# Gated delta-net layer with modulation, layer norms and gated feed-forward

A Trainium2 kernel in Tile, and a series of changes to it. Each change is traced through the code, then its result is given.

The kernel forms modulation columns from `c`, builds a scaled and shifted transposed input `hT`, and projects it through `w_in` mostly in groups of 512 columns. Each fp32 operand of a projection is split into a high and a low F32R part, and three matmuls per k-tile accumulate in PSUM. Generator tasks released by `advance` interleave convolution, the triangular solve, the state update and the z gating with the projection matmuls. An output projection, a layer norm, a gated feed-forward and a second layer norm follow. Rotating pool slots tie the buffers together: a tile waits for its tag's slot, and tracked dependencies order every read after its write.

## The inputs

The reference program's inputs, by name, type and shape:

~~~text
x: float32 [1, 256, 2048]
c: float32 [1, 2048]
positions: int32 [1, 256]
mod_w: float32 [1, 2048, 12288]
mod_b: float32 [1, 12288]
ln_g: float32 [1, 2, 2048]
ln_b: float32 [1, 2, 2048]
ffn_w_gu: float32 [1, 2048, 11264]
ffn_w_down: float32 [1, 5632, 2048]
gdn_w_in: float32 [1, 2048, 12352]
gdn_conv_w: float32 [1, 4, 8192]
gdn_a_log: float32 [1, 32]
gdn_dt_bias: float32 [1, 32]
gdn_norm_w: float32 [1, 128]
gdn_w_out: float32 [1, 4096, 2048]
nsa_w_in: float32 [0, 2048, 5168]
nsa_cmp_pe: float32 [0, 2, 32, 128]
nsa_cmp_w1: float32 [0, 2, 4096, 128]
nsa_cmp_w2: float32 [0, 2, 128, 128]
nsa_w_out: float32 [0, 2048, 2048]
~~~

## The kernel

This version passes the check below. Parts that the changes do not touch are left out, as marked.

~~~python
from contextlib import ExitStack, contextmanager
from heapq import heappop, heappush
import concourse.bass as bass
import concourse.tile as tile
from concourse import mybir
from concourse._compat import with_exitstack
F32 = mybir.dt.float32
F32R = mybir.dt.float32r
I32 = mybir.dt.int32
AF = mybir.ActivationFunctionType
OP = mybir.AluOpType
PSUM = bass.MemoryType.PSUM
DRAM = bass.MemoryType.DRAM
D = 2048
S = 256
KT = D // 128
FF = 5632
FT = FF // 128
NQ = 4
ALPHA = 2.0 ** 0.25
LN_EPS = 1e-5
NORM_EPS = 1e-6
QSCALE = 128.0 ** -0.5
@with_exitstack
def gdn_layer_kernel(ctx: ExitStack, tc: tile.TileContext, x, c, mod_w, mod_b, ln_g, ln_b,
                     w_gu, w_down, w_in, conv_w, a_log, dt_bias, norm_w, w_out, out):
    nc = tc.nc
    SPLIT, MOD0, MODEVERY = 10, 30.0, 0.95
    MGAP, CGAP0, CGAP, CSTEP = 1.5, 1.0, 2.0, 2.3
    CONV, PAIR, SILU = 0.2, 0.4, 2.4
    GDN, LAGAP, LA1, LA2, LA3, SOLVE, HOP = 3.0, 0.5, 0.3, 0.6, 1.5, 5.4, 0.6
    ALONE, MACW, ZW, OW = 1.5, 1.0, 0.1, 0.3
    consts = ctx.enter_context(tc.tile_pool(name="consts", bufs=1))
    work = ctx.enter_context(tc.tile_pool(name="work", bufs=2))
    stream = ctx.enter_context(tc.tile_pool(name="stream", bufs=1))
    held = ctx.enter_context(tc.tile_pool(name="held", bufs=1))
    psum = ctx.enter_context(tc.tile_pool(name="psum", bufs=1, space=PSUM))
    dram = ctx.enter_context(tc.tile_pool(name="dram", bufs=2, space=DRAM))
    act = nc.scalar.activation
    tt = nc.vector.tensor_tensor
    ts = nc.vector.tensor_scalar
    stt = nc.vector.scalar_tensor_tensor
    mm = nc.tensor.matmul
    tr = nc.tensor.transpose
    @contextmanager
    def at(p):
        old = tc.cur_priority
        tc.cur_priority = int((p + 200) * 1000)
        yield
        tc.cur_priority = old
    tasks = []
    now = [0.0]
    def spawn(t, gen):
        heappush(tasks, (t, len(seq), gen))
        seq.append(gen)
    seq = []
    def drain(but=None):
        while any(x_[2] is not but for x_ in tasks):
            advance(now[0] + 0.1)
    def advance(t):
        now[0] = t
        while tasks and tasks[0][0] <= t:
            t0, i, gen = heappop(tasks)
            with at(t0):
                d = next(gen, None)
            if d is not None:
                heappush(tasks, (t0 + d, i, gen))
    def pj():
        return psum.tile([128, 512], F32, name="pj", tag="pj", bufs=4)
    def tp():
        return psum.tile([128, 512], F32, name="tp", tag="tp", bufs=2)
    def gd():
        return psum.tile([128, 512], F32, name="gd", tag="gd", bufs=2)
    def f32(t):
        return t.bitcast(F32)
    x2 = x.rearrange("b s d -> (b s) d")
    out2 = out.rearrange("b s d -> (b s) d")
    mod_w2 = mod_w.rearrange("l k n -> (l k) n")
    w_in2 = w_in.rearrange("l k n -> (l k) n")
    w_out2 = w_out.rearrange("l k n -> (l k) n")
    w_gu2 = w_gu.rearrange("l k n -> (l k) n")
    w_down2 = w_down.rearrange("l k n -> (l k) n")
    crow = work.tile([16, 128], F32, name="crow", tag="rows", bufs=2)
    nc.sync.dma_start(crow, c.rearrange("b (k p) -> (b k) p", p=128))
    brow = work.tile([128, 128], F32, name="brow", tag="rows", bufs=2)
    nc.sync.dma_start(brow[:96], mod_b.rearrange("l (j p) -> (l j) p", p=128))
    jp = work.tile([128, 128], I32, name="jp", tag="hf", bufs=2)
    nc.gpsimd.iota(jp, pattern=[[1, 128]], base=0, channel_multiplier=-1)
    ident = consts.tile([128, 128], F32, name="ident")
    ts(ident, jp, 0.0, None, op0=OP.is_equal)
    upper = consts.tile([128, 128], F32, name="upper")
    ts(upper, jp, 0.0, None, op0=OP.is_ge)
    ones = upper[:, 127:128]
    mhalf = consts.tile([128, 16], F32, name="mhalf")
    nc.vector.memset(mhalf, -0.5)
    below = consts.tile([128, 128], F32, name="below")
    ts(below, jp, 0.0, -1e30, op0=OP.is_gt, op1=OP.mult)
    pbit = work.tile([128, 1], I32, name="pbit", tag="gw0", bufs=1)
    nc.gpsimd.iota(pbit, pattern=[[0, 1]], base=0, channel_multiplier=1)
    ts(pbit, pbit, 4, 1, op0=OP.logical_shift_right, op1=OP.bitwise_and)
    parity = consts.tile([128, 2], F32, name="parity")
    nc.vector.tensor_copy(parity[:, 1:2], pbit)
    ts(parity[:, 0:1], parity[:, 1:2], -1.0, 1.0, op0=OP.mult, op1=OP.add)
    csil = crow
    act(csil, crow, AF.Silu)
    p = tp()
    tr(p[:, :16], csil, ident[:16, :16])
    cond = consts.tile([128, 16], F32, name="cond")
    nc.vector.tensor_copy(cond, p[:, :16])
    def columns(src, n, name):
        o = consts.tile([128, n], F32, name=name)
        def steps():
            r = work.tile([128, 128], F32, name="prow", tag="rows", bufs=2)
            nc.gpsimd.dma_start(r[:n], src)
            yield 1.5
            p = tp()
            tr(p[:, :n], r[:n], ident[:n, :n])
            nc.vector.tensor_copy(o, p[:, :n])
        return o, steps()
    p = tp()
    tr(p[:, :96], brow[:96], ident[:96, :96])
    modb = consts.tile([128, 96], F32, name="modb")
    nc.vector.tensor_copy(modb, p[:, :96])
# ... lines 124 to 130 left out
    alogB = consts.tile([128, 32], F32, name="alogB")
    dtB = consts.tile([128, 32], F32, name="dtB")
    def gate_rows():
        nc.gpsimd.dma_start(alogB, a_log.to_broadcast([128, 32]))
        nc.gpsimd.dma_start(dtB, dt_bias.to_broadcast([128, 32]))
        return
        yield
    for t, gen in ((1.0, cw0_), (2.0, cw1_), (4.0, gate_rows()), (16.0, lng_), (18.0, lnb_), (20.0, nwc_)):
        spawn(t, gen)
    xt = [held.tile([128, D], F32, name=f"x{t}", tag=f"o{t}") for t in range(2)]
    pos = [0]
    def wsrc(w, k0, nk, c0, ncol):
        return w[k0 * 128:(k0 + nk) * 128, c0:c0 + ncol].rearrange("(k p) c -> p k c", p=128)
    def load_split(src, shape, n, lead=None):
        a, b = shape
        raw = stream.tile([128, a * b], F32, name="raw", tag="raw", bufs=4)
        with at(n - SPLIT if lead is None else lead):
            nc.sync.dma_start(raw.rearrange("p (a b) -> p a b", a=a), src)
            hi = stream.tile([128, a * b], F32R, name="wh", tag="wh", bufs=4)
            lo = stream.tile([128, a * b], F32R, name="wl", tag="wl", bufs=4)
            act(hi, raw, AF.Copy)
            tt(lo, raw, f32(hi), op=OP.subtract)
        return hi, lo
    class Group:
        def __init__(self, w, c0, hi, lo, nk, done, alloc=pj):
            self.w, self.c0, self.hi, self.lo, self.nk, self.done, self.alloc = w, c0, hi, lo, nk, done, alloc
            self.ps = None
        def chunk(self, k0, lead=None, nk=4, outer=False):
            if self.ps is None:
                self.ps = [self.alloc(), self.alloc()]
            n = pos[0]
            w = [load_split(wsrc(self.w, k0 + 2 * i, 2, self.c0, 512), (2, 512), n + i / 2, lead)
                 for i in range(nk // 2)]
            order = [(kl, t) for kl in range(nk) for t in range(2)]
            if outer or k0 + nk == self.nk:
                order = [(kl, t) for t in range(2) for kl in range(nk)]
            for i, (kl, t) in enumerate(order):
                advance(n + i / 8)
                with at(n + i / 8):
                    k = k0 + kl
                    self.product(self.ps[t], k, t, kl, w, k == 0, k == self.nk - 1)
                    if k == self.nk - 1:
                        self.done(t, self.ps[t])
            pos[0] += nk / 4
        def product(self, ps, k, t, kl, w, start, stop):
            wh, wl = (a[:, (kl % 2) * 512:(kl % 2 + 1) * 512] for a in w[kl // 2])
            sh, sl = self.hi(k, t), self.lo(k, t)
            mm(ps, sh, wh, start=start, stop=False)
            mm(ps, sh, wl, start=False, stop=False)
            mm(ps, sl, wh, start=False, stop=stop)
        def run(self, last=4, first=4):
            self.chunk(0, nk=first, outer=first > 4)
            for k0 in range(first, self.nk - last, 4):
                self.chunk(k0)
            self.chunk(self.nk - last, nk=last)
    class PartGroup(Group):
        def __init__(self, *args, tiles):
            super().__init__(*args)
            self.tiles = tiles
        def chunk(self, k0, lead=None, nk=4):
            n = pos[0]
            ps = [self.alloc(), self.alloc()]
            w = [load_split(wsrc(self.w, k0 + 2 * i, 2, self.c0, 512), (2, 512), n + i / 2, lead)
                 for i in range(nk // 2)]
            for t in range(2):
                for kl in range(nk):
                    i = t * nk + kl
                    advance(n + i * nk / 32)
                    with at(n + i * nk / 32):
                        self.product(ps[t], k0 + kl, t, kl, w, kl == 0, kl == nk - 1)
                with at(n + (t + 1) * nk / 8):
                    if k0 == 0:
                        self.nat = getattr(self, "nat", []) + [self.tiles[t]()]
                        act(self.nat[t], ps[t], AF.Copy)
                    else:
                        tt(self.nat[t], ps[t], self.nat[t], op=OP.add)
                    if k0 + nk == self.nk:
                        self.done(t, None, self.nat[t])
            pos[0] += nk / 4
    sc1 = consts.tile([128, KT], F32, name="sc1")
    sh1 = consts.tile([128, KT], F32, name="sh1")
    sc2 = consts.tile([128, KT], F32, name="sc2")
    sh2 = consts.tile([128, KT], F32, name="sh2")
    ga1 = consts.tile([128, KT], F32, name="ga1")
    ga2 = consts.tile([128, KT], F32, name="ga2")
    def mac(acc, w, k):
        if k == 0:
            return ts(acc, w, cond[:, 0:1], None, op0=OP.mult)
        return stt(acc, w, cond[:, k:k + 1], acc, op0=OP.mult, op1=OP.add)
    def to_columns(p, hw, nb):
        acc = work.tile([128, 256], F32, name="sums", tag="hf", bufs=2)
        act(acc[:, 0:hw], p[:, 0:hw], AF.Copy)
        q = tp()
        for i in range(nb):
            mm(q[:, 4 * i:4 * i + 4], acc[:, i * 128:(i + 1) * 128], ident[:, 0:128:32], start=True, stop=True)
        return q[:, 0:4 * nb].rearrange("p (i j) -> p j i", j=4)
    mod_pairs = mod_w2.rearrange("(k p) (s c) -> p k s c", p=128, c=D)
    def mods_first(k0, nk, tags, t0, gap, by_dve):
        cols, hw = nk * 128, nk * 64
        per = 1024 // cols
        p = tp()
        rest = None
        for u in range(KT // per):
            pool, tag, n = tags[u % len(tags)]
            raw = pool.tile([128, per, 2 * cols], F32, name="mraw0", tag=tag, bufs=n)
            with at(t0 + gap * u):
                for kl in range(per):
                    nc.sync.dma_start(raw[:, kl].rearrange("p (s c) -> p s c", s=2),
                                      mod_pairs[:, per * u + kl, 0:2, k0 * 128:(k0 + nk) * 128])
            with at(t0 + gap * (u + 0.5)):
                for kl in range(per):
                    k = per * u + kl
                    if u in by_dve:
                        if rest is None:
                            rest = work.tile([128, 1024], F32, name="macc", tag="macc", bufs=1)
                            ts(rest[:, 0:2 * cols], raw[:, kl], cond[:, k:k + 1], None, op0=OP.mult)
                        else:
                            stt(rest[:, 0:2 * cols], raw[:, kl], cond[:, k:k + 1], rest[:, 0:2 * cols],
                                op0=OP.mult, op1=OP.add)
                        continue
                    for j in range(4):
                        mm(p[32 * j:32 * j + 32, 0:hw], cond[:, k:k + 1].to_broadcast([128, 32]),
                           raw[:, kl, j * hw:(j + 1) * hw], start=(k == 0), stop=(k == KT - 1))
                if rest is not None and u == max(by_dve) + 1:
                    for j in range(4):
                        mm(p[32 * j:32 * j + 32, 0:hw], ones.to_broadcast([128, 32]),
                           rest[:, j * hw:(j + 1) * hw], start=False, stop=False)
        with at(t0 + gap * (KT // per)):
            qv = to_columns(p, hw, nk // 2)
            def halves(a):
                return a[:, k0:k0 + nk].rearrange("p (h i) -> p h i", h=2)
            stt(halves(sc1), qv[:, 2:4], 1.0, halves(modb[:, 16:32]), op0=OP.add, op1=OP.add)
            tt(halves(sh1), qv[:, 0:2], halves(modb[:, 0:16]), op=OP.add)
    def mods_late(dst, j0, plus, every, pin=False):
        def load(i):
            raw = stream.tile([128, 1024], F32, name="mraw", tag="mraw", bufs=2)
            half, k = divmod(i, KT)
            c0 = j0 * 128 + half * 1024
            nc.sync.dma_start(raw, mod_w2[k * 128:(k + 1) * 128, c0:c0 + 1024])
            return raw
        ahead = [load(0)]
        for i in range(2 * KT):
# ... lines 273 to 275 left out
            if k == 0:
                acc = work.tile([128, 1024], F32, name="macc", tag="macc", bufs=1)
# ... lines 278 to 282 left out
            if k == KT - 1:
                yield MACW
                p = tp()
                for j in range(4):
                    mm(p[32 * j:32 * j + 32, 0:256], ones.to_broadcast([128, 32]), acc[:, j * 256:(j + 1) * 256],
                       start=True, stop=True)
                qv = to_columns(p, 256, 2)
                j = half * 8
                stt(dst[:, j:j + 8].rearrange("p (j i) -> p j i", j=4), qv, plus,
                    modb[:, j0 + j:j0 + j + 8].rearrange("p (j i) -> p j i", j=4), op0=OP.add, op1=OP.add)
    def h_tiles(tags, names):
        r = {}
        for part in range(2):
            for half in range(2):
                r[part, half] = held.tile([128, 8, 256], F32R, name=f"{names}{part}{half}",
                                          tag=tags[2 * part + half])
        return r
    hT = h_tiles(["h0", "h1", "h2", "h3"], "hT")
    def h_hi(k, t):
        return hT[0, k // 8][:, k % 8, t * 128:(t + 1) * 128]
    def h_lo(k, t):
        return hT[1, k // 8][:, k % 8, t * 128:(t + 1) * 128]
    def affine_split(src, dst, k, scale, shift):
        p = tp()
        for kk in range(2):
            for t in range(2):
                tr(p[:, kk * 256 + t * 128:kk * 256 + (t + 1) * 128],
                   src[t][:, (k + kk) * 128:(k + kk + 1) * 128], ident)
        hh = dst[0, k // 8][:, k % 8:k % 8 + 2, :].rearrange("p a b -> p (a b)")
        hl = dst[1, k // 8][:, k % 8:k % 8 + 2, :].rearrange("p a b -> p (a b)")
        hf = work.tile([128, 512], F32, name="hf", tag="hf", bufs=2)
        for kk in range(2):
            sl = slice(kk * 256, (kk + 1) * 256)
            act(hh[:, sl], p[:, sl], AF.Identity, scale=scale[:, k + kk:k + kk + 1], bias=shift[:, k + kk:k + kk + 1])
        for kk in range(2):
            sl = slice(kk * 256, (kk + 1) * 256)
            ts(hf[:, sl], p[:, sl], scale[:, k + kk:k + kk + 1], shift[:, k + kk:k + kk + 1], op0=OP.mult, op1=OP.add)
        tt(hl, hf, f32(hh), op=OP.subtract)
    gp_ctx = tc.tile_pool(name="gdn", bufs=1)
    gp = gp_ctx.__enter__()
    def tap(i, ct):
        half, o = divmod(i, 2)
        return cw[half][:, o * 64 + ct:o * 64 + ct + 1]
    beta = consts.tile([128, 2, 32], F32, name="beta")
    gc = consts.tile([128, 2, 32], F32, name="gc")
    ngc = consts.tile([128, 2, 32], F32, name="ngc")
    egc = consts.tile([128, 32], F32, name="egc")
    negc = consts.tile([128, 32], F32, name="negc")
    XN = gp.tile([64, 16, 64], F32, name="XN", tag="XN", bufs=1)
    nc.gpsimd.memset(XN[0:32, :, 32:64], 0.0)
    kse = consts.tile([128, 32], F32, name="kse")
    def gates(ps):
        bT = work.tile([128, 256], F32, name="bT", tag="hf", bufs=2)
# ... lines 336 to 339 left out
        ba = work.tile([128, 2, 64], F32, name="ba", tag="hf", bufs=2)
        nc.vector.tensor_copy(ba, p[:, 0:128].rearrange("p (a b) -> p a b", a=2))
        nA = work.tile([128, 32], F32, name="nA", tag="gw0", bufs=1)
        act(nA, alogB, AF.Exp)
        e = work.tile([128, 2, 32], F32, name="e", tag="gw1", bufs=1)
# ... lines 345 to 347 left out
        xa = work.tile([128, 2, 32], F32, name="xa", tag="gw2", bufs=1)
        tt(xa, ba[:, :, 32:64], dtB[:, None, :].to_broadcast([128, 2, 32]), op=OP.add)
        ab = work.tile([128, 2, 32], F32, name="ab", tag="gw3", bufs=1)
        stt(ab, xa, -1.0, xa, op0=OP.mult, op1=OP.max)
        en = work.tile([128, 2, 32], F32, name="en", tag="gw1", bufs=1)
        act(en, ab, AF.Exp, scale=-1.0)
        s = work.tile([128, 2, 32], F32, name="s", tag="gw3", bufs=1)
# ... lines 355 to 357 left out
        s2 = work.tile([128, 2, 32], F32, name="s2", tag="gw1", bufs=1)
        tt(s2, s, s, op=OP.mult)
        q = work.tile([128, 2, 32], F32, name="q", tag="gw4", bufs=1)
# ... lines 361 to 378 left out
    def conv_silu(nat, h, ct, dst):
# ... lines 380 to 383 left out
        y = gp.tile([128, 512], F32, name="cy", tag="cy", bufs=3)
# ... lines 385 to 396 left out
    def evac(t, ps):
        n = gp.tile([128, 512], F32, name="nat", tag="nat", bufs=4)
        act(n, ps, AF.Copy)
        return n
    def qk_pair(q, which, nat, h, ss, both):
# ... lines 402 to 404 left out
        if q not in kq:
            kq[q] = gp.tile([128, 4, 2, 256], F32, name="kq", tag="kq", bufs=2)
        if which == 0 and q not in knat:
            knat[q] = gp.tile([128, 4, 128], F32, name="knat", tag="knat", bufs=2)
# ... lines 409 to 421 left out
    def qk_norm(q, which, ss, both):
# ... lines 423 to 425 left out
        r = work.tile([128, 2, 4], F32, name="rn", tag=f"rn{which}", bufs=2)
        nc.gpsimd.tensor_tensor(r.rearrange("p a b -> p (a b)"), ss.rearrange("p a b -> p (a b)"),
                                mhalf[:, 0:8], op=OP.pow)
        r2 = work.tile([128, 2, 4, 2], F32, name="rr", tag=f"rr{which}", bufs=2)
        ts(r2, r[:, :, :, None].to_broadcast([128, 2, 4, 2]), 1.0 if which == 0 else QSCALE, None, op0=OP.mult)
        (rk2 if which == 0 else rq2)[q] = r2.rearrange("p a b c -> p a (b c)")
        if which == 0:
            i2 = work.tile([128, 2, 4, 2], F32, name="ik", tag="ik", bufs=2)
            tt(i2, r2, ss[:, :, :, None].to_broadcast([128, 2, 4, 2]), op=OP.mult)
            ik2[q] = i2.rearrange("p a b c -> p a (b c)")
        return
        yield
    def v_pair(q, half, nat, h):
        ct0 = 32 + q * 8 + half * 4
        vT = yield from conv_silu(nat, h, ct0 + h, None)
        while q not in ik2:
            yield 0.2
        p = tp()
        for c in range(2):
            for i in range(2):
                tr(p[:, c * 256 + i * 128:c * 256 + (i + 1) * 128], vT[:, i, c * 128:(c + 1) * 128], ident)
        hq = half * 4 + h
        for c in range(2):
            for i in range(2):
                act(oq[q][:, c, hq + i, :], p[:, c * 256 + i * 128:c * 256 + (i + 1) * 128], AF.Copy,
                    scale=ik2[q][:, c, hq + i:hq + i + 1])
    def la_task(q, c, g, sc):
        kqq, hv, la = kq[q], q * 8, LA[q]
        s0 = c * 8 + g * 4
        dg = gp.tile([128, 4, 128], F32, name="dg", tag="V", bufs=3)
        for i in range(4):
            h = hv + g * 4 + i
            act(dg[:, i, :], below, AF.Identity, bias=gc[:, c, h:h + 1])
        yield LA1
        pb = gd()
        for i in range(4):
            tr(pb[:, i * 128:(i + 1) * 128], dg[:, i, :], ident)
        dm = gp.tile([128, 4, 128], F32, name="dm", tag="V", bufs=3)
        for i in range(4):
            h = hv + g * 4 + i
            act(dm[:, i, :], pb[:, i * 128:(i + 1) * 128], AF.Exp, bias=ngc[:, c, h:h + 1])
        yield LA2
        pk = gd()
        for n in range(2):
            nn = g * 2 + n
            mm(pk[:, n * 256:(n + 1) * 256], kqq[:, nn, 0, c * 128:(c + 1) * 128],
               kqq[:, nn, :, c * 128:(c + 1) * 128], start=True, stop=True)
        for i in range(4):
            h = g * 4 + i
            src = pk[:, (i // 2) * 256:(i // 2 + 1) * 256].rearrange("p (a b) -> p a b", a=2)
            stt(la[:, s0 + i], src, sc[:, 0, c, h:h + 1], dm[:, i, None, :].to_broadcast([128, 2, 128]),
                op0=OP.mult, op1=OP.mult)
    def solve_task(q):
        la = LA[q]
        diag = gp.tile([128, 16, 32], F32, name="diag", tag="diag", bufs=1)
        for b in range(4):
            sl = slice(32 * b, 32 * b + 32)
            act(diag[sl], la[sl, :, 0, sl], AF.Copy)
        LD = gp.tile([128, 32, 32], F32, name="LD", tag="LD", bufs=1)
        nc.vector.transpose(LD.rearrange("p i (d s) -> p i d s", d=2),
                            diag.rearrange("p s i -> p i s")[:, :, None, :].to_broadcast([128, 32, 2, 16]))
        X = gp.tile([128, 32, 16], F32, name="X", tag="X", bufs=1)
        nc.gpsimd.memset(X, 0.0)
        for d in range(2):
            nc.gpsimd.tensor_copy(X.rearrange("p i c -> p (i c)")[:, 16 * d:512:33],
                                  parity[:, d:d + 1].to_broadcast([128, 16]))
        for j in range(31):
            n, m = 31 - j, j // 2 + 1
            tmp = gp.tile([128, 136], F32, name="tmp", tag="tmp", bufs=1)
            tv = tmp[:, 0:n * m].rearrange("p (a b) -> p a b", a=n)
            tt(tv, LD[:, j + 1:32, j:j + 1].to_broadcast([128, n, m]),
               X[:, j, None, 0:m].to_broadcast([128, n, m]), op=OP.mult)
            tt(X[:, j + 1:32, 0:m], X[:, j + 1:32, 0:m], tv, op=OP.subtract)
        XD = gp.tile([128, 16, 32], F32, name="XD", tag="diag", bufs=1)
        nc.vector.transpose(XD.rearrange("p s (c d) -> p c d s", d=2), X.rearrange("p i c -> p c i"))
        XT = gp.tile([128, 16, 32], F32, name="XT", tag="X", bufs=1)
# ... lines 502 to 513 left out
        nP = gp.tile([128, 16, 32], F32, name="nP", tag="X", bufs=1)
# ... lines 515 to 526 left out
        nP6 = gp.tile([128, 16, 64], F32, name="nP6", tag="LD", bufs=1)
# ... lines 528 to 541 left out
    def state_task(q, g, sc):
        la, kqq, o, hv, om = LA[q], kq[q], oq[q], q * 8, omq[q]
        g4 = slice(g * 4, g * 4 + 4)
        def four(p):
            return p.rearrange("p (a b) -> p a b", a=4)
# ... lines 547 to 549 left out
        V = gp.tile([128, 4, 128], F32, name="V", tag="V", bufs=3)
        Vs = gp.tile([128, 4, 128], F32, name="Vs", tag="V", bufs=3)
# ... lines 552 to 558 left out
        St = gp.tile([128, 4, 128], F32, name="St", tag="St", bufs=1)
# ... lines 560 to 580 left out
        Qs = gp.tile([128, 4, 128], F32, name="Qs", tag="V", bufs=3)
# ... lines 582 to 588 left out
        V2 = gp.tile([128, 4, 128], F32, name="V2", tag="V", bufs=3)
# ... lines 590 to 598 left out
    def gdn(q):
# ... lines 600 to 602 left out
        LA[q] = gp.tile([128, 16, 2, 128], F32, name="LA", tag="LA", bufs=1)
        sc = work.tile([128, 2, 2, 8], F32, name="gsc", tag="gsc", bufs=2)
# ... lines 605 to 612 left out
        omq[q] = work.tile([128, 2, 8], F32, name="om", tag="om", bufs=2)
# ... lines 614 to 618 left out
        f = work.tile([128, 2, 8], F32, name=f"fo{q}", tag=f"fo{q}", bufs=1)
        t = work.tile([128, 2, 8], F32, name="ft", tag="ft", bufs=1)
# ... lines 621 to 627 left out
    def conv_start():
        t = max(now[0] + CONV, conv_free[0])
        conv_free[0] = t + CSTEP
        return t
    def qk_done(q, which):
        nat = []
        def done(t, ps, n=None):
            nat.append(evac(t, ps) if n is None else n)
            if t == 0:
                return
            both = []
            ss = work.tile([128, 2, 4], F32, name="ss", tag="ss", bufs=2)
            t1 = conv_start()
            for h in (0, 2):
                spawn(t1 + PAIR / 2 * h, qk_pair(q, which, nat, h, ss, both))
            spawn(t1 + PAIR + SILU + 0.6, qk_norm(q, which, ss, both))
        return done
    def v_done(q, half):
        nat = []
        def done(t, ps, n=None):
            nat.append(evac(t, ps) if n is None else n)
            if t == 0:
                return
            if q not in oq:
                oq[q] = held.tile([128, 2, 8, 128], F32, name=f"oq{q}", tag=f"o{q}")
            t1 = conv_start()
            for h in (0, 2):
                spawn(t1 + PAIR / 2 * h, v_pair(q, half, nat, h))
            if half == 1:
                spawn(t1 - CONV + GDN, gdn(q))
        return done
    def oT_places():
        for _ in range(2):
            a = gp.tile([128, 2, 2, 512], F32R, name="oTa", tag="kq", bufs=2)
            for i in range(2):
                yield a[:, i, 0], a[:, i, 1]
        a = gp.tile([128, 4, 2, 512], F32R, name="oTb", tag="LA", bufs=1)
        for i in range(4):
            yield a[:, i, 0], a[:, i, 1]
        for tags in ((("knat", 2), ("knat", 2)), (("V", 3), ("V", 3)), (("X", 1), ("diag", 1)), (("V", 3), ("St", 1)),
                     (("cy", 3), ("cy", 3)), (("nat", 4), ("nat", 4)), (("nat", 4), ("nat", 4))):
            yield tuple(gp.tile([128, 512], F32R, name="oTc", tag=t, bufs=n) for t, n in tags)
        a = gp.tile([128, 2, 512], F32R, name="oTd", tag="LD", bufs=1)
# ... lines 671 to 673 left out
    def o_task(k2):
        p = tp()
        for i in range(2):
            q, h = divmod(2 * k2 + i, 8)
            for t in range(2):
                tr(p[:, i * 256 + t * 128:i * 256 + (t + 1) * 128], oq[q][:, t, h, :], ident)
        oT[k2] = tuple(a.rearrange("p (a b) -> p a b", a=2) for a in next(places))
        split_into(*oT[k2], p, nwc)
    z_count = {}
    def z_done(q, half):
# ... lines 684 to 696 left out
        def done(t, ps):
            n = gp.tile([128, 512], F32, name="nat", tag="nat", bufs=4)
            act(n, ps, AF.Silu)
            spawn(now[0] + ZW, apply(t, n))
        return done
    def split_into(hi, lo, src, scale=None):
        sv = src.rearrange("p (a b) -> p a b", a=2)
        if scale is None:
            act(hi, sv, AF.Copy)
            tt(lo, sv, f32(hi), op=OP.subtract)
        else:
            act(hi, sv, AF.Copy, scale=scale)
            stt(lo, sv, scale, f32(hi), op0=OP.mult, op1=OP.subtract)
    def pair_of(store):
        def hi(k, t):
            return store[k // 2][0][:, k % 2, t * 128:(t + 1) * 128]
        def lo(k, t):
            return store[k // 2][1][:, k % 2, t * 128:(t + 1) * 128]
        return hi, lo
    def pair_tiles(pool, tag):
        return tuple(pool.tile([128, 2, 256], F32R, name=f"{tag}{p}", tag=f"{tag}{p}") for p in "hl")
    def gate_row(tag, cols, name):
        row = held.tile([128, D], F32, name=name, tag=tag)
        for g in range(4):
            p = tp()
            for i in range(4):
                k = 4 * g + i
                tr(p[:, i * 128:(i + 1) * 128], cols[:, k:k + 1].to_broadcast([128, 128]), ident)
            act(row[:, g * 512:(g + 1) * 512], p, AF.Copy)
        return row
    def residual(row, g, t, ps, xin, st):
        sl = slice(g * 512, (g + 1) * 512)
        y = work.tile([128, 512], F32, name="ry", tag="hf", bufs=2)
        tt(y, ps, row[:, sl], op=OP.mult)
        stt(xin[t][:, sl], xin[t][:, sl], ALPHA, y, op0=OP.mult, op1=OP.add)
        nc.vector.bn_stats(st[t][:, g, :], xin[t][:, sl])
    def stat_tiles():
        return [work.tile([128, 4, 6], F32, name=f"st{t}", tag=f"st{t}", bufs=1) for t in range(2)]
    def norm_scalars(st, t):
        mv = work.tile([128, 2], F32, name="mv", tag="mv", bufs=2)
        nc.vector.bn_aggr(mv, st[t])
        rs = work.tile([128, 4], F32, name="rs", tag="rs", bufs=2)
        ts(rs[:, 0:1], mv[:, 1:2], LN_EPS, None, op0=OP.add)
        nc.gpsimd.tensor_tensor(rs[:, 1:2], rs[:, 0:1], mhalf[:, 0:1], op=OP.pow)
        stt(rs[:, 2:3], mv[:, 0:1], -1.0, rs[:, 1:2], op0=OP.mult, op1=OP.mult)
        return mv[:, 0:1], rs[:, 1:2], rs[:, 2:3]
    early = [(held, "o2", 1), (held, "o3", 1), (gp, "kq", 2), (gp, "kq", 2), (gp, "LA", 1)]
    def spare(*tags):
        return [lambda tag=tag, n=n: gp.tile([128, 512], F32, name="part", tag=tag, bufs=n) for tag, n in tags]
    def spare2(tag, n):
        both = []
        def half(t):
            if t == 0:
                both.append(gp.tile([128, 2, 512], F32, name="part", tag=tag, bufs=n))
            return both[-1][:, t]
        return [lambda: half(0), lambda: half(1)]
    first = (Group(w_in2, 2048, h_hi, h_lo, KT, qk_done(0, 0)),
             Group(w_in2, 0, h_hi, h_lo, KT, qk_done(0, 1)),
             PartGroup(w_in2, 4096, h_hi, h_lo, KT, v_done(0, 0), gd, tiles=spare(("V", 3), ("V", 3))),
             PartGroup(w_in2, 4608, h_hi, h_lo, KT, v_done(0, 1), gd, tiles=spare(("V", 3), ("X", 1))),
             PartGroup(w_in2, 2560, h_hi, h_lo, KT, qk_done(1, 0), gd, tiles=spare(("diag", 1), ("St", 1))),
             PartGroup(w_in2, 512, h_hi, h_lo, KT, qk_done(1, 1), gd, tiles=spare2("LD", 1)))
    t0 = -100.0
    for k0 in range(0, KT, 4):
        mods_first(k0, 4, early, t0, MGAP, (1, 3, 5) if k0 else ())
        with at(t0 + 8.2 * MGAP):
            for t in range(2):
                nc.sync.dma_start(xt[t][:, k0 * 128:(k0 + 4) * 128],
                                  x2[t * 128:(t + 1) * 128, k0 * 128:(k0 + 4) * 128])
        with at(t0 + 8.2 * MGAP + 0.5):
            for k in range(k0, k0 + 4, 2):
                affine_split(xt, hT, k, sc1, sh1)
        t0 += 8.5 * MGAP
        for i, group in enumerate(first):
            group.chunk(k0, t0 + CGAP0 + CGAP * i)
    n = pos[0]
    ba_w = [load_split(wsrc(w_in2, 8 * i, 8, 12224, 128), (8, 128), n - 1 + i / 2) for i in range(2)]
    with at(n - 4):
        pp = gd()[:, 0:256]
        for k in range(KT):
            wh, wl = (a[:, (k % 8) * 128:(k % 8 + 1) * 128] for a in ba_w[k // 8])
            hh, hl = hT[0, k // 8][:, k % 8, :], hT[1, k // 8][:, k % 8, :]
            mm(pp, wh, hh, start=(k == 0), stop=False)
            mm(pp, wl, hh, start=False, stop=False)
            mm(pp, wh, hl, start=False, stop=(k == KT - 1))
        gates(pp)
    def late_mods():
        yield from mods_late(ga1, 32, 1.0, MODEVERY)
        yield from mods_late(sc2, 64, 1.0, MODEVERY)
        yield from mods_late(sh2, 48, 0.0, MODEVERY)
        tt(A2, lng[:, 0:KT], sc2, op=OP.mult)
        tt(B2, lnb[:, 0:KT], sc2, op=OP.mult)
        tt(B2, B2, sh2, op=OP.add)
    A2 = consts.tile([128, KT], F32, name="A2")
    B2 = consts.tile([128, KT], F32, name="B2")
    mods_gen = late_mods()
    spawn(MOD0, mods_gen)
    def z_group(q, half):
        Group(w_in2, 8192 + q * 1024 + half * 512, h_hi, h_lo, KT, z_done(q, half)).run()
    for q in range(1, NQ):
        if q > 1:
            Group(w_in2, 2048 + q * 512, h_hi, h_lo, KT, qk_done(q, 0)).run()
            Group(w_in2, q * 512, h_hi, h_lo, KT, qk_done(q, 1)).run()
        for half in range(2):
            Group(w_in2, 4096 + q * 1024 + half * 512, h_hi, h_lo, KT, v_done(q, half)).run()
        if q == 1:
            z_group(0, 0)
    for z in range(1, 2 * NQ):
        z_group(z // 2, z % 2)
    z1 = pos[0]
    drain(mods_gen)
    with at(z1 - 2):
        r = [held.tile([128, D], F32, name=f"r{t}", tag=f"h{t}") for t in range(2)]
        for t in range(2):
            nc.gpsimd.dma_start(r[t], x2[t * 128:(t + 1) * 128, :])
        row1 = gate_row("h2", ga1, "ga1row")
        st1 = stat_tiles()
    def out_done(g):
        def done(t, ps):
            with at(now[0] - (40 if g == 3 else 0)):
                residual(row1, g, t, ps, r, st1)
        return done
    for g in range(4):
        Group(w_out2, g * 512, *pair_of(oT), 32, out_done(g)).run(8 if g == 3 else 4)
    gp_ctx.__exit__(None, None, None)
    drain()
    with at(pos[0] - 40):
        h2T = h_tiles(["o0", "o1", "o2", "o3"], "h2T")
        scalars = {}
    def ln1(t, k):
# ... lines 827 to 834 left out
        hf = work.tile([128, 4, 128], F32, name="hf", tag="hf", bufs=2)
# ... lines 836 to 849 left out
    def h2_hi(k, t):
        return h2T[0, k // 8][:, k % 8, t * 128:(t + 1) * 128]
    def h2_lo(k, t):
        return h2T[1, k // 8][:, k % 8, t * 128:(t + 1) * 128]
    NACT, NLATE = 13, 19
    st2 = stat_tiles()
    x1s = dram.tile([2, 128, D], F32, name="x1s", tag="x1s", bufs=1)
    aT, gates_ = {}, {}
    n0 = pos[0]
    with at(n0 + 16):
        for src, op in ((ln_g, OP.mult), (ln_b, OP.add)):
            row = held.tile([128, D], F32, name="lrow", tag="h2")
# ... lines 862 to 868 left out
    ht = [held.tile([128, 8, 256], F32R, name=f"ht{i}", tag=f"h{i}") for i in range(3)]
# ... lines 870 to 875 left out
    with tc.tile_pool(name="ph3", bufs=1, reuse_waits="tile") as p3:
        def gate_done(j):
            def done(t, ps):
                gates_[j, t] = p3.tile([128, 512], F32, name="sg", tag="sg", bufs=2)
                act(gates_[j, t], ps, AF.Silu)
            return done
        nats = {}
        def up_done(j):
            def done(t, ps):
                nats[j, t] = p3.tile([128, 512], F32, name="an", tag="an", bufs=6)
                tt(nats[j, t], ps, gates_[j, t], op=OP.mult)
            return done
        def act_task(key):
            j, i2 = divmod(key, 2)
            p = tp()
            for i in range(2):
                for t in range(2):
                    tr(p[:, i * 256 + t * 128:i * 256 + (t + 1) * 128],
                       nats[j, t][:, (2 * i2 + i) * 128:(2 * i2 + i + 1) * 128], ident)
            aT[key] = late[key] if key >= NACT else pair_tiles(p3, f"aT{key}")
            split_into(*aT[key], p)
            return
            yield
        for j in range(11):
            Group(w_gu2, j * 512, h2_hi, h2_lo, KT, gate_done(j)).run(8 if j == 0 else 4, 8 if j == 0 else 4)
            Group(w_gu2, FF + j * 512, h2_hi, h2_lo, KT, up_done(j)).run()
            if j == 10:
                lt = [held.tile([128, 8, 256], F32R, name=f"lt{i}", tag=f"o{i}") for i in range(2)]
# ... lines 904 to 908 left out
        drain()
        with at(pos[0]):
            for key in range(NLATE, 22):
                for _ in act_task(key):
                    pass
        row2 = gate_row("h3", ga2, "ga2row")
        r2 = [held.tile([128, D], F32, name=f"rr{t}", tag=f"o{2 + t}") for t in range(2)]
        for t in range(2):
            nc.gpsimd.dma_start(r2[t], x1s[t])
        lrow = {}
        def finish(t):
            with at(now[0] - 40):
                mean, rstd, _ = norm_scalars(st2, t)
            for g in range(4):
                sl = slice(g * 512, (g + 1) * 512)
                ot = r2[t][:, sl]
                stt(ot, ot, mean, lrow[0, g], op0=OP.subtract, op1=OP.mult)
                stt(ot, ot, rstd, lrow[1, g], op0=OP.mult, op1=OP.add)
                nc.sync.dma_start(out2[t * 128:(t + 1) * 128, sl], ot)
        def down_done(g):
            def done(t, ps):
                with at(now[0] - (40 if g == 3 else 0)):
                    residual(row2, g, t, ps, r2, st2)
                if g == 3:
                    finish(t)
            return done
        for g in range(4):
            if g == 1:
                for i, src in enumerate((ln_g, ln_b)):
                    for gg in range(4):
                        tag, n = ("sg", 2) if i and gg > 1 else ("an", 6)
                        lrow[i, gg] = p3.tile([128, 512], F32, name=f"l{i}{gg}", tag=tag, bufs=n)
                        nc.gpsimd.dma_start(lrow[i, gg], src[:, 1, gg * 512:(gg + 1) * 512].to_broadcast([128, 512]))
            Group(w_down2, g * 512, *pair_of(aT), FT, down_done(g)).run(8 if g == 3 else 4)
_INS = ['x', 'c', 'mod_w', 'mod_b', 'ln_g', 'ln_b', 'ffn_w_gu', 'ffn_w_down', 'gdn_w_in', 'gdn_conv_w',
        'gdn_a_log', 'gdn_dt_bias', 'gdn_norm_w', 'gdn_w_out']
_OUTS = [((1, S, D), 'float32')]
def kernel(**inputs):
# ... lines 947 to 953 left out
    for name in _INS:
        a = _np.ascontiguousarray(inputs[name])
        arrays[f"in_{name}_dram"] = a
        args.append(nc.dram_tensor(f"in_{name}_dram", a.shape, _mybir.dt.from_np(a.dtype), kind="ExternalInput").ap())
    for i, (shape, dtype) in enumerate(_OUTS):
        dt = _mybir.dt.from_np(_np.dtype(dtype))
        args.append(nc.dram_tensor(f"out_{i}_dram", shape, dt, kind="ExternalOutput").ap())
# ... lines 961 to 966 left out
~~~

## The check

Each version is built for the chip and then run in the instruction-level simulator with its race detector on. The run must end, and the outputs must be finite and agree with the reference within bounds. A version can fail by a data race (a PSUM bank conflict among them), a semaphore race, a deadlock, NaN or inf, wrong values, a read of memory that it has not written, or a refusal by the build. The simulator fills memory that was never written with NaN and refuses most reads of bytes that still belong to an earlier tile. Tile gives a tile its slot at its first write; tiles of one tag take their slots in the order in which the code first writes them, while other ready work may be reordered; a deadlock over slots is found when the kernel is built.

## Change 1, to the kernel above

~~~diff
--- before.py
+++ after.py
@@ -28,7 +28,7 @@
     SPLIT, MOD0, MODEVERY = 10, 30.0, 0.95
     MGAP, CGAP0, CGAP, CSTEP = 1.5, 1.0, 2.0, 2.3
     CONV, PAIR, SILU = 0.2, 0.4, 2.4
-    GDN, LAGAP, LA1, LA2, LA3, SOLVE, HOP = 3.0, 0.5, 0.3, 0.6, 1.5, 5.4, 0.6
+    GDN, LAGAP, LA3, SOLVE, HOP = 3.0, 0.7, 1.5, 5.4, 0.6
     ALONE, MACW, ZW, OW = 1.5, 1.0, 0.1, 0.3
     consts = ctx.enter_context(tc.tile_pool(name="consts", bufs=1))
     work = ctx.enter_context(tc.tile_pool(name="work", bufs=2))
@@ -93,8 +93,6 @@
     ones = upper[:, 127:128]
     mhalf = consts.tile([128, 16], F32, name="mhalf")
     nc.vector.memset(mhalf, -0.5)
-    below = consts.tile([128, 128], F32, name="below")
-    ts(below, jp, 0.0, -1e30, op0=OP.is_gt, op1=OP.mult)
     pbit = work.tile([128, 1], I32, name="pbit", tag="gw0", bufs=1)
     nc.gpsimd.iota(pbit, pattern=[[0, 1]], base=0, channel_multiplier=1)
     ts(pbit, pbit, 4, 1, op0=OP.logical_shift_right, op1=OP.bitwise_and)
@@ -452,29 +450,28 @@
     def la_task(q, c, g, sc):
         kqq, hv, la = kq[q], q * 8, LA[q]
         s0 = c * 8 + g * 4
-        dg = gp.tile([128, 4, 128], F32, name="dg", tag="V", bufs=3)
+        pb = gd()
         for i in range(4):
             h = hv + g * 4 + i
-            act(dg[:, i, :], below, AF.Identity, bias=gc[:, c, h:h + 1])
-        yield LA1
-        pb = gd()
-        for i in range(4):
-            tr(pb[:, i * 128:(i + 1) * 128], dg[:, i, :], ident)
-        dm = gp.tile([128, 4, 128], F32, name="dm", tag="V", bufs=3)
-        for i in range(4):
-            h = hv + g * 4 + i
-            act(dm[:, i, :], pb[:, i * 128:(i + 1) * 128], AF.Exp, bias=ngc[:, c, h:h + 1])
-        yield LA2
+            tr(pb[:, i * 128:(i + 1) * 128], gc[:, c, h:h + 1].to_broadcast([128, 128]), ident)
         pk = gd()
         for n in range(2):
             nn = g * 2 + n
             mm(pk[:, n * 256:(n + 1) * 256], kqq[:, nn, 0, c * 128:(c + 1) * 128],
                kqq[:, nn, :, c * 128:(c + 1) * 128], start=True, stop=True)
+        dm = gp.tile([128, 4, 128], F32, name="dm", tag="V", bufs=3)
+        for i in range(4):
+            h = hv + g * 4 + i
+            act(dm[:, i, :], pb[:, i * 128:(i + 1) * 128], AF.Exp, bias=ngc[:, c, h:h + 1])
+        nc.gpsimd.affine_select(dm, dm, pattern=[[0, 4], [1, 128]], compare_op=OP.is_ge, fill=0.0,
+                                base=0, channel_multiplier=-1)
         for i in range(4):
             h = g * 4 + i
             src = pk[:, (i // 2) * 256:(i // 2 + 1) * 256].rearrange("p (a b) -> p a b", a=2)
             stt(la[:, s0 + i], src, sc[:, 0, c, h:h + 1], dm[:, i, None, :].to_broadcast([128, 2, 128]),
                 op0=OP.mult, op1=OP.mult)
+        return
+        yield
     def solve_task(q):
         la = LA[q]
         diag = gp.tile([128, 16, 32], F32, name="diag", tag="diag", bufs=1)
@@ -918,13 +915,20 @@
         lrow = {}
         def finish(t):
             with at(now[0] - 40):
-                mean, rstd, _ = norm_scalars(st2, t)
-            for g in range(4):
-                sl = slice(g * 512, (g + 1) * 512)
-                ot = r2[t][:, sl]
-                stt(ot, ot, mean, lrow[0, g], op0=OP.subtract, op1=OP.mult)
-                stt(ot, ot, rstd, lrow[1, g], op0=OP.mult, op1=OP.add)
-                nc.sync.dma_start(out2[t * 128:(t + 1) * 128, sl], ot)
+                mean, rstd, shift = norm_scalars(st2, t)
+            shares = ((0, 0, 512, True), (1, 0, 512, True), (2, 0, 512, False), (3, 0, 512, False)) if t == 0 else (
+                (0, 0, 512, True), (1, 0, 512, True), (3, 0, 512, False), (2, 0, 256, True), (2, 256, 512, False))
+            for g, c0, c1, by_dve in shares:
+                ot = r2[t][:, g * 512 + c0:g * 512 + c1]
+                gamma, bias = (lrow[i, g][:, c0:c1] for i in range(2))
+                if by_dve:
+                    stt(ot, ot, mean, gamma, op0=OP.subtract, op1=OP.mult)
+                    stt(ot, ot, rstd, bias, op0=OP.mult, op1=OP.add)
+                else:
+                    act(ot, ot, AF.Identity, scale=rstd, bias=shift)
+                    nc.gpsimd.tensor_tensor(ot, ot, gamma, op=OP.mult)
+                    nc.gpsimd.tensor_tensor(ot, ot, bias, op=OP.add)
+                nc.sync.dma_start(out2[t * 128:(t + 1) * 128, g * 512 + c0:g * 512 + c1], ot)
         def down_done(g):
             def done(t, ps):
                 with at(now[0] - (40 if g == 3 else 0)):
~~~

The change has la_task transpose gc directly, apply Exp, then zero the masked part of dm with affine_select, and shares the final normalization in finish among three engines. Two things are to be checked: whether every element of dm stays finite through Exp and affine_select, and whether the shares in finish cover each output column once with the same scale, shift, gamma and bias.

Transposing `gc[:, c, h:h + 1].to_broadcast([128, 128])` puts gc of token x into column x of every partition of pb. With the bias `ngc[:, c, h:h + 1]`, gc negated, the Exp works on gc[x] − gc[p]. Swapping p and x changes the sign of that exponent, so a kept decay of e^-89 at x > p has a mirror of e^89 at x < p. The fp32 range ends at 3.4e38, which is e^88.7. A log decay of 0.7 per token sums to 88.9 over 127 steps, and the rate from `act(nA, alogB, AF.Exp)` has no bound. `affine_select` runs after the Exp, so the Exp writes infinities into dm where p is large and x small.

In `finish` the shares cover columns 0 to 2048 once for each t, and shift is −mean·rstd, so that place holds.

The select puts 0.0 over the infinities before `stt` reads dm, so no infinity would reach `la`. The check still fails the version on the inf that the Exp produced.

Verdict: it produces NaN or inf.

Result: the version produced NaN or inf.

~~~text
NonfiniteError: dt.float32@gd_2089_set+256:[[512, 128], [1, 128]]_acted has 595 nonfinite elements, 3.631591796875%
~~~

## Change 2, to the kernel above

This one passes the check and is taken as given; a later change starts from it.

~~~diff
--- before.py
+++ after.py
@@ -28,7 +28,7 @@
     SPLIT, MOD0, MODEVERY = 10, 30.0, 0.95
     MGAP, CGAP0, CGAP, CSTEP = 1.5, 1.0, 2.0, 2.3
     CONV, PAIR, SILU = 0.2, 0.4, 2.4
-    GDN, LAGAP, LA1, LA2, LA3, SOLVE, HOP = 3.0, 0.5, 0.3, 0.6, 1.5, 5.4, 0.6
+    GDN, LAGAP, LA3, SOLVE, HOP = 3.0, 0.7, 1.5, 5.4, 0.6
     ALONE, MACW, ZW, OW = 1.5, 1.0, 0.1, 0.3
     consts = ctx.enter_context(tc.tile_pool(name="consts", bufs=1))
     work = ctx.enter_context(tc.tile_pool(name="work", bufs=2))
@@ -93,8 +93,6 @@
     ones = upper[:, 127:128]
     mhalf = consts.tile([128, 16], F32, name="mhalf")
     nc.vector.memset(mhalf, -0.5)
-    below = consts.tile([128, 128], F32, name="below")
-    ts(below, jp, 0.0, -1e30, op0=OP.is_gt, op1=OP.mult)
     pbit = work.tile([128, 1], I32, name="pbit", tag="gw0", bufs=1)
     nc.gpsimd.iota(pbit, pattern=[[0, 1]], base=0, channel_multiplier=1)
     ts(pbit, pbit, 4, 1, op0=OP.logical_shift_right, op1=OP.bitwise_and)
@@ -452,29 +450,29 @@
     def la_task(q, c, g, sc):
         kqq, hv, la = kq[q], q * 8, LA[q]
         s0 = c * 8 + g * 4
-        dg = gp.tile([128, 4, 128], F32, name="dg", tag="V", bufs=3)
+        pb = gd()
         for i in range(4):
             h = hv + g * 4 + i
-            act(dg[:, i, :], below, AF.Identity, bias=gc[:, c, h:h + 1])
-        yield LA1
-        pb = gd()
-        for i in range(4):
-            tr(pb[:, i * 128:(i + 1) * 128], dg[:, i, :], ident)
-        dm = gp.tile([128, 4, 128], F32, name="dm", tag="V", bufs=3)
-        for i in range(4):
-            h = hv + g * 4 + i
-            act(dm[:, i, :], pb[:, i * 128:(i + 1) * 128], AF.Exp, bias=ngc[:, c, h:h + 1])
-        yield LA2
+            tr(pb[:, i * 128:(i + 1) * 128], gc[:, c, h:h + 1].to_broadcast([128, 128]), ident)
         pk = gd()
         for n in range(2):
             nn = g * 2 + n
             mm(pk[:, n * 256:(n + 1) * 256], kqq[:, nn, 0, c * 128:(c + 1) * 128],
                kqq[:, nn, :, c * 128:(c + 1) * 128], start=True, stop=True)
+        dm = gp.tile([128, 4, 128], F32, name="dm", tag="V", bufs=3)
+        act(dm, pb.rearrange("p (a b) -> p a b", a=4), AF.Copy)
+        nc.gpsimd.affine_select(dm, dm, pattern=[[0, 4], [1, 128]], compare_op=OP.is_ge, fill=-1e30,
+                                base=0, channel_multiplier=-1)
+        for i in range(4):
+            h = hv + g * 4 + i
+            act(dm[:, i, :], dm[:, i, :], AF.Exp, bias=ngc[:, c, h:h + 1])
         for i in range(4):
             h = g * 4 + i
             src = pk[:, (i // 2) * 256:(i // 2 + 1) * 256].rearrange("p (a b) -> p a b", a=2)
             stt(la[:, s0 + i], src, sc[:, 0, c, h:h + 1], dm[:, i, None, :].to_broadcast([128, 2, 128]),
                 op0=OP.mult, op1=OP.mult)
+        return
+        yield
     def solve_task(q):
         la = LA[q]
         diag = gp.tile([128, 16, 32], F32, name="diag", tag="diag", bufs=1)
~~~

## Change 3, on top of change 2

~~~diff
--- before.py
+++ after.py
@@ -916,13 +916,20 @@
         lrow = {}
         def finish(t):
             with at(now[0] - 40):
-                mean, rstd, _ = norm_scalars(st2, t)
-            for g in range(4):
-                sl = slice(g * 512, (g + 1) * 512)
-                ot = r2[t][:, sl]
-                stt(ot, ot, mean, lrow[0, g], op0=OP.subtract, op1=OP.mult)
-                stt(ot, ot, rstd, lrow[1, g], op0=OP.mult, op1=OP.add)
-                nc.sync.dma_start(out2[t * 128:(t + 1) * 128, sl], ot)
+                mean, rstd, shift = norm_scalars(st2, t)
+            shares = ((0, 0, 512, True), (1, 0, 512, True), (2, 0, 512, False), (3, 0, 512, False)) if t == 0 else (
+                (0, 0, 512, True), (1, 0, 512, True), (3, 0, 512, False), (2, 0, 256, True), (2, 256, 512, False))
+            for g, c0, c1, by_dve in shares:
+                ot = r2[t][:, g * 512 + c0:g * 512 + c1]
+                gamma, bias = (lrow[i, g][:, c0:c1] for i in range(2))
+                if by_dve:
+                    stt(ot, ot, mean, gamma, op0=OP.subtract, op1=OP.mult)
+                    stt(ot, ot, rstd, bias, op0=OP.mult, op1=OP.add)
+                else:
+                    act(ot, ot, AF.Identity, scale=rstd, bias=shift)
+                    nc.gpsimd.tensor_tensor(ot, ot, gamma, op=OP.mult)
+                    nc.gpsimd.tensor_tensor(ot, ot, bias, op=OP.add)
+                nc.sync.dma_start(out2[t * 128:(t + 1) * 128, g * 512 + c0:g * 512 + c1], ot)
         def down_done(g):
             def done(t, ps):
                 with at(now[0] - (40 if g == 3 else 0)):
~~~

The change divides the final normalization in finish, so that some column ranges stay on the Vector engine and others use an activation followed by two GpSimd tensor_tensor operations. Two things are to be checked: whether scale=rstd with bias=shift, then gamma and bias, equals the two stt steps, and whether the shares cover every column of r2[t] once, with each store following its last write.

`norm_scalars` writes mean into mv, rstd into `rs[:, 1:2]` and mean·(−1)·rstd into `rs[:, 2:3]`, now named shift. The Trainium skill's page "ScalarE: Activation LUTs" gives an activation as func(scale·in + bias), so `act(ot, ot, AF.Identity, scale=rstd, bias=shift)` yields (ot − mean)·rstd. The two GpSimd steps multiply by gamma and add bias. The two `stt` compute ((ot − mean)·gamma)·rstd + bias, the same product with two factors exchanged. Both operands of the GpSimd steps lie in SBUF: `r2` in held and `lrow` in p3.

For t = 0 the shares are g = 0 to 3 with 0 to 512 each, 2048 columns. For t = 1 they are g = 0, 1 and 3 in full, and g = 2 as 0 to 256 and 256 to 512, again 2048 without overlap. gamma and bias take the same c0 and c1 as ot. In each pass the store is the last statement and reads the slice that the second `stt` or the second `tensor_tensor` wrote, so the tracked dependency places it after that write.

Verdict: it passes the check.

Result: the version passed the check.

## Change 4, to the kernel above

~~~diff
--- before.py
+++ after.py
@@ -26,7 +26,7 @@
                      w_gu, w_down, w_in, conv_w, a_log, dt_bias, norm_w, w_out, out):
     nc = tc.nc
     SPLIT, MOD0, MODEVERY = 10, 30.0, 0.95
-    MGAP, CGAP0, CGAP, CSTEP = 1.5, 1.0, 2.0, 2.3
+    MGAP, CLEAD, CSTEP = 1.5, 1.2, 2.3
     CONV, PAIR, SILU = 0.2, 0.4, 2.4
     GDN, LAGAP, LA1, LA2, LA3, SOLVE, HOP = 3.0, 0.5, 0.3, 0.6, 1.5, 5.4, 0.6
     ALONE, MACW, ZW, OW = 1.5, 1.0, 0.1, 0.3
@@ -231,8 +231,7 @@
         p = tp()
         rest = None
         for u in range(KT // per):
-            pool, tag, n = tags[u % len(tags)]
-            raw = pool.tile([128, per, 2 * cols], F32, name="mraw0", tag=tag, bufs=n)
+            raw = tags[u % len(tags)]().rearrange("p (a b) -> p a b", a=per)
             with at(t0 + gap * u):
                 for kl in range(per):
                     nc.sync.dma_start(raw[:, kl].rearrange("p (s c) -> p s c", s=2),
@@ -302,12 +301,14 @@
         return hT[0, k // 8][:, k % 8, t * 128:(t + 1) * 128]
     def h_lo(k, t):
         return hT[1, k // 8][:, k % 8, t * 128:(t + 1) * 128]
-    def affine_split(src, dst, k, scale, shift):
-        p = tp()
+    def transposed(src, k, alloc):
+        p = alloc()
         for kk in range(2):
             for t in range(2):
                 tr(p[:, kk * 256 + t * 128:kk * 256 + (t + 1) * 128],
                    src[t][:, (k + kk) * 128:(k + kk + 1) * 128], ident)
+        return p
+    def affine_split(p, dst, k, scale, shift):
         hh = dst[0, k // 8][:, k % 8:k % 8 + 2, :].rearrange("p a b -> p (a b)")
         hl = dst[1, k // 8][:, k % 8:k % 8 + 2, :].rearrange("p a b -> p (a b)")
         hf = work.tile([128, 512], F32, name="hf", tag="hf", bufs=2)
@@ -740,7 +741,11 @@
         nc.gpsimd.tensor_tensor(rs[:, 1:2], rs[:, 0:1], mhalf[:, 0:1], op=OP.pow)
         stt(rs[:, 2:3], mv[:, 0:1], -1.0, rs[:, 1:2], op0=OP.mult, op1=OP.mult)
         return mv[:, 0:1], rs[:, 1:2], rs[:, 2:3]
-    early = [(held, "o2", 1), (held, "o3", 1), (gp, "kq", 2), (gp, "kq", 2), (gp, "LA", 1)]
+    la0 = gp.tile([128, 2, 2048], F32, name="la0", tag="LA", bufs=1)
+    early = [lambda: held.tile([128, 2048], F32, name="mraw0", tag="o2"),
+             lambda: gp.tile([128, 2048], F32, name="mraw0", tag="kq", bufs=2),
+             lambda: gp.tile([128, 2048], F32, name="mraw0", tag="kq", bufs=2),
+             lambda: la0[:, 0], lambda: la0[:, 1]]
     def spare(*tags):
         return [lambda tag=tag, n=n: gp.tile([128, 512], F32, name="part", tag=tag, bufs=n) for tag, n in tags]
     def spare2(tag, n):
@@ -750,25 +755,38 @@
                 both.append(gp.tile([128, 2, 512], F32, name="part", tag=tag, bufs=n))
             return both[-1][:, t]
         return [lambda: half(0), lambda: half(1)]
+    def spare_v1():
+        both = []
+        def half(t):
+            if t == 0:
+                both.append(held.tile([128, 2, 512], F32, name="part", tag="o3"))
+            return both[0][:, t]
+        return [lambda: half(0), lambda: half(1)]
     first = (Group(w_in2, 2048, h_hi, h_lo, KT, qk_done(0, 0)),
              Group(w_in2, 0, h_hi, h_lo, KT, qk_done(0, 1)),
              PartGroup(w_in2, 4096, h_hi, h_lo, KT, v_done(0, 0), gd, tiles=spare(("V", 3), ("V", 3))),
              PartGroup(w_in2, 4608, h_hi, h_lo, KT, v_done(0, 1), gd, tiles=spare(("V", 3), ("X", 1))),
              PartGroup(w_in2, 2560, h_hi, h_lo, KT, qk_done(1, 0), gd, tiles=spare(("diag", 1), ("St", 1))),
-             PartGroup(w_in2, 512, h_hi, h_lo, KT, qk_done(1, 1), gd, tiles=spare2("LD", 1)))
-    t0 = -100.0
-    for k0 in range(0, KT, 4):
-        mods_first(k0, 4, early, t0, MGAP, (1, 3, 5) if k0 else ())
-        with at(t0 + 8.2 * MGAP):
+             PartGroup(w_in2, 512, h_hi, h_lo, KT, qk_done(1, 1), gd, tiles=spare2("LD", 1)),
+             PartGroup(w_in2, 5120, h_hi, h_lo, KT, v_done(1, 0), gd, tiles=spare_v1()))
+    t0, k0 = -100.0, 0
+    for nk, by_dve in ((2, ()), (2, (1,)), (4, (1, 3, 5)), (4, (1, 3, 5)), (4, (1, 3, 5))):
+        units = KT * nk // 8
+        mods_first(k0, nk, early, t0, MGAP, by_dve)
+        with at(t0 + MGAP * (units - 2 if k0 == 0 else units + 0.2)):
             for t in range(2):
-                nc.sync.dma_start(xt[t][:, k0 * 128:(k0 + 4) * 128],
-                                  x2[t * 128:(t + 1) * 128, k0 * 128:(k0 + 4) * 128])
-        with at(t0 + 8.2 * MGAP + 0.5):
-            for k in range(k0, k0 + 4, 2):
-                affine_split(xt, hT, k, sc1, sh1)
-        t0 += 8.5 * MGAP
+                nc.sync.dma_start(xt[t][:, k0 * 128:(k0 + nk) * 128],
+                                  x2[t * 128:(t + 1) * 128, k0 * 128:(k0 + nk) * 128])
+        for k in range(k0, k0 + nk, 2):
+            with at(t0 + MGAP * (units - 1 if k0 == 0 else units + 0.2) + 0.5):
+                p = transposed(xt, k, tp if k0 else gd)
+            with at(t0 + MGAP * (units + 0.2) + 0.5):
+                affine_split(p, hT, k, sc1, sh1)
+        step = MGAP * (units + 0.5)
+        t0 += step
         for i, group in enumerate(first):
-            group.chunk(k0, t0 + CGAP0 + CGAP * i)
+            group.chunk(k0, t0 - CLEAD + step / 8.5 * i, nk)
+        k0 += nk
     n = pos[0]
     ba_w = [load_split(wsrc(w_in2, 8 * i, 8, 12224, 128), (8, 128), n - 1 + i / 2) for i in range(2)]
     with at(n - 4):
@@ -798,7 +816,8 @@
             Group(w_in2, 2048 + q * 512, h_hi, h_lo, KT, qk_done(q, 0)).run()
             Group(w_in2, q * 512, h_hi, h_lo, KT, qk_done(q, 1)).run()
         for half in range(2):
-            Group(w_in2, 4096 + q * 1024 + half * 512, h_hi, h_lo, KT, v_done(q, half)).run()
+            if q > 1 or half:
+                Group(w_in2, 4096 + q * 1024 + half * 512, h_hi, h_lo, KT, v_done(q, half)).run()
         if q == 1:
             z_group(0, 0)
     for z in range(1, 2 * NQ):
~~~

The change splits the first mods_first block in two, takes the first transposed tile from gd, reworks the early buffers around la0, and computes the v_done(1, 0) projection early in o3. Two things are to be checked: whether the spare_v1 sums stay intact until v_pair reads them and free o3 before oq[3], and whether la0 and the gd tile release their slots before LA[0] and the PartGroup tiles need them.

`PartGroup.chunk` calls `self.tiles[t]()` only at `k0 == 0`. There half(0) makes one [128, 2, 512] tile of tag o3 and half(1) returns its second plane. The Copy at k0 = 0 fills each plane, and the adds at k0 = 2, 4, 8 and 12 complete it. Only when k0 + nk reaches 16 is it handed to `v_done(1, 0)`, which spawns two `v_pair` tasks at t = 1. `early` no longer names o3, so part is that tag's first tile and `oq[3]` follows it. `v_pair` hands nat to `conv_silu` alone, ahead of its loop on `ik2`, which the k projection in `first` fills for q = 1; it writes `oq[1]`, not `oq[3]`, so o3 comes free.

la0 and `LA[0]` are both 4096 floats per partition. la0's last readers are units 3 and 4 of the block at k0 = 12, which need loads, cond, macc and tp, never LA. That block's `mods_first` stands before the chunk that calls `v_done(0, 1)`, which spawns `gdn(0)`. gd serves `transposed` once, at k = 0. Its readers in `affine_split` need sc1, sh1 and an hf tile, no gd slot, so both gd slots reach the PartGroups.

Verdict: it passes the check.

Result: the version passed the check.

## Change 5, on top of change 3

~~~diff
--- before.py
+++ after.py
@@ -28,7 +28,7 @@
     SPLIT, MOD0, MODEVERY = 10, 30.0, 0.95
     MGAP, CGAP0, CGAP, CSTEP = 1.5, 1.0, 2.0, 2.3
     CONV, PAIR, SILU = 0.2, 0.4, 2.4
-    GDN, LAGAP, LA3, SOLVE, HOP = 3.0, 0.7, 1.5, 5.4, 0.6
+    GDN, LAGAP, LA1, LA2, LA3, SOLVE, HOP = 3.0, 0.5, 0.3, 0.6, 1.5, 5.4, 0.6
     ALONE, MACW, ZW, OW = 1.5, 1.0, 0.1, 0.3
     consts = ctx.enter_context(tc.tile_pool(name="consts", bufs=1))
     work = ctx.enter_context(tc.tile_pool(name="work", bufs=2))
@@ -93,6 +93,8 @@
     ones = upper[:, 127:128]
     mhalf = consts.tile([128, 16], F32, name="mhalf")
     nc.vector.memset(mhalf, -0.5)
+    below = consts.tile([128, 128], F32, name="below")
+    ts(below, jp, 0.0, -1e30, op0=OP.is_gt, op1=OP.mult)
     pbit = work.tile([128, 1], I32, name="pbit", tag="gw0", bufs=1)
     nc.gpsimd.iota(pbit, pattern=[[0, 1]], base=0, channel_multiplier=1)
     ts(pbit, pbit, 4, 1, op0=OP.logical_shift_right, op1=OP.bitwise_and)
@@ -450,29 +452,29 @@
     def la_task(q, c, g, sc):
         kqq, hv, la = kq[q], q * 8, LA[q]
         s0 = c * 8 + g * 4
+        dg = gp.tile([128, 4, 128], F32, name="dg", tag="V", bufs=3)
+        for i in range(4):
+            h = hv + g * 4 + i
+            act(dg[:, i, :], below, AF.Identity, bias=gc[:, c, h:h + 1])
+        yield LA1
         pb = gd()
         for i in range(4):
+            tr(pb[:, i * 128:(i + 1) * 128], dg[:, i, :], ident)
+        dm = gp.tile([128, 4, 128], F32, name="dm", tag="V", bufs=3)
+        for i in range(4):
             h = hv + g * 4 + i
-            tr(pb[:, i * 128:(i + 1) * 128], gc[:, c, h:h + 1].to_broadcast([128, 128]), ident)
+            act(dm[:, i, :], pb[:, i * 128:(i + 1) * 128], AF.Exp, bias=ngc[:, c, h:h + 1])
+        yield LA2
         pk = gd()
         for n in range(2):
             nn = g * 2 + n
             mm(pk[:, n * 256:(n + 1) * 256], kqq[:, nn, 0, c * 128:(c + 1) * 128],
                kqq[:, nn, :, c * 128:(c + 1) * 128], start=True, stop=True)
-        dm = gp.tile([128, 4, 128], F32, name="dm", tag="V", bufs=3)
-        act(dm, pb.rearrange("p (a b) -> p a b", a=4), AF.Copy)
-        nc.gpsimd.affine_select(dm, dm, pattern=[[0, 4], [1, 128]], compare_op=OP.is_ge, fill=-1e30,
-                                base=0, channel_multiplier=-1)
-        for i in range(4):
-            h = hv + g * 4 + i
-            act(dm[:, i, :], dm[:, i, :], AF.Exp, bias=ngc[:, c, h:h + 1])
         for i in range(4):
             h = g * 4 + i
             src = pk[:, (i // 2) * 256:(i // 2 + 1) * 256].rearrange("p (a b) -> p a b", a=2)
             stt(la[:, s0 + i], src, sc[:, 0, c, h:h + 1], dm[:, i, None, :].to_broadcast([128, 2, 128]),
                 op0=OP.mult, op1=OP.mult)
-        return
-        yield
     def solve_task(q):
         la = LA[q]
         diag = gp.tile([128, 16, 32], F32, name="diag", tag="diag", bufs=1)
~~~

The change restores the below mask, the dg tile and the two yields in la_task, in place of affine_select on dm, and keeps the divided normalization in finish. Two things are to be checked: whether dg and dm, held across the yields, share the three V slots with state_task without a deadlock, and whether below is computed from jp before the hf slot of jp is reused.

dg is read by four `tr` and then frees its V slot; dm is read by four `stt` and frees its own. The lines from `dg = gp.tile` to the last `stt`, the yields `LA1` and `LA2`, and LAGAP = 0.5 are now word for word those of the kernel above, which passes with the same three V slots and the same `state_task`. What still differs from that kernel is `finish`. It runs inside the p3 pool, after `gp_ctx.__exit__`, and the only tiles it allocates are mv and rs, so it takes no V, gd or LA slot. The order of first writes in V is therefore the passing one.

jp sits in tag hf with two slots and has three readers: the `ts` into ident, upper and below. All three stand before `columns` and before any later hf tile, such as sums or bT. A slot is released only after every accessor of its tile, so jp's slot passes on after `ts(below, jp, 0.0, -1e30, op0=OP.is_gt, op1=OP.mult)` has read it. below itself lives in consts under its own tag and is never recycled.

Verdict: it passes the check.

Result: the version passed the check.
